# A change to a kernel

A Trainium2 kernel in Tile. Each change is traced through the code before it is run; then its result is given, and at the end why.

## The inputs

From the reference program:

~~~python
D_MODEL = 1024
BATCH = 1
SEQ = 2048
DEPTH = 1
N_MIXERS = 2
N_MEM = 256
MEM_HEADS = 4
MEM_HD = 64
SB_HEADS = 12
SB_HD = 64
SB_BLOCK = 128
HG_HEADS = 6
HG_DK = 128
HG_DV = 128
HG_CHUNK = 64
D_FF = 4 * D_MODEL
D_MIX = SB_HEADS * SB_HD + MEM_HEADS * MEM_HD
SB_PROJ = 3 * SB_HEADS * SB_HD + MEM_HEADS * MEM_HD
HG_PROJ = 2 * HG_HEADS * HG_DK + 2 * HG_HEADS * HG_DV + MEM_HEADS * MEM_HD
N_LAYERS_A = (DEPTH + N_MIXERS - 1) // N_MIXERS
N_LAYERS_B = (DEPTH + N_MIXERS - 2) // N_MIXERS
DN_ALPHA = (2 * DEPTH) ** 0.25
DN_BETA = (8 * DEPTH) ** -0.25
LN_EPS = 1e-5
RMS_EPS = 1e-6
kernel_name = "hybrid_stickbreak_hgrn2_memxattn_deepnorm"
_drawn_inputs = setup_inputs
def setup_inputs(seed: int = 0) -> dict:
    key = jax.random.key(seed)
    ks = jax.random.split(key, 16)
    d_hg = HG_HEADS * HG_DK
    nrm = jax.random.normal
    return {
        "x": nrm(ks[0], (BATCH, SEQ, D_MODEL), jnp.float32),
        "mem": nrm(ks[1], (BATCH, N_MEM, D_MODEL), jnp.float32),
        "w_in_sb": nrm(ks[2], (N_LAYERS_A, D_MODEL, SB_PROJ), jnp.float32) * D_MODEL ** -0.5,
        "w_in_hg": nrm(ks[3], (N_LAYERS_B, D_MODEL, HG_PROJ), jnp.float32) * D_MODEL ** -0.5,
        "w_mem_kv": nrm(ks[4], (DEPTH, D_MODEL, 2 * MEM_HEADS * MEM_HD), jnp.float32) * D_MODEL ** -0.5,
        "lower_bounds": 1.0 + 0.1 * nrm(ks[5], (DEPTH, d_hg), jnp.float32),
        "hg_norm_g": 1.0 + 0.05 * nrm(ks[6], (N_LAYERS_B, HG_HEADS * HG_DV), jnp.float32),
        "w_out": nrm(ks[7], (DEPTH, D_MIX, D_MODEL), jnp.float32) * (D_MIX ** -0.5 * DN_BETA),
        "ln_mix_g": 1.0 + 0.05 * nrm(ks[8], (DEPTH, D_MODEL), jnp.float32),
        "ln_mix_b": 0.02 * nrm(ks[9], (DEPTH, D_MODEL), jnp.float32),
        "w_up": nrm(ks[10], (DEPTH, D_MODEL, D_FF), jnp.float32) * D_MODEL ** -0.5,
        "w_down": nrm(ks[11], (DEPTH, D_FF, D_MODEL), jnp.float32) * (D_FF ** -0.5 * DN_BETA),
        "ln_ffn_g": 1.0 + 0.05 * nrm(ks[12], (DEPTH, D_MODEL), jnp.float32),
        "ln_ffn_b": 0.02 * nrm(ks[13], (DEPTH, D_MODEL), jnp.float32),
    }
def setup_inputs(seed=0):
    import zlib
    import numpy as np
    out = dict(_drawn_inputs(seed))
    spreads = {}
    factors = {'ln_mix_b': 2.728, 'ln_ffn_b': 2.755}
    for name, (base, spread) in spreads.items():
        noise = np.random.default_rng([zlib.crc32(name.encode()), seed]).standard_normal(out[name].shape)
        drawn = base * np.exp(spread * noise) if base else spread * noise
        out[name] = __import__('jax').numpy.asarray(drawn.astype(out[name].dtype))
    for name, factor in factors.items():
        out[name] = (out[name] * factor).astype(out[name].dtype)
    return out
~~~

## The kernel

This version passes the check below. Parts that the changes do not touch are left out, as marked.

~~~python
import math
from contextlib import ExitStack, nullcontext
import concourse.bass as bass
import concourse.tile as tile
from concourse import mybir
from concourse.masks import make_identity
from concourse._compat import with_exitstack
F32 = mybir.dt.float32
F16 = mybir.dt.float16
BF16 = mybir.dt.bfloat16
AF = mybir.ActivationFunctionType
ALU = mybir.AluOpType
AX = mybir.AxisListType
P = 128
C = 512
HD = 64
ALPHA = 2.0 ** 0.25
EPS = 1e-5
SX = 2.0 ** 5
SW = 2.0 ** 11
SP = 2.0 ** 14
SH = 2.0 ** 2
SD = 2.0 ** 12
ISQ = 1.0 / SW
SCORE = HD ** -0.5 / (SX * SX)
ISSUE = mybir.DependencyInfo(mybir.DependencyClass.NoSync, mybir.DependencyReason.DATA)
MASKED = -(2.0 ** 66)
@with_exitstack
def trunk_layer(ctx: ExitStack, tc: tile.TileContext, x, mem, w_in, w_kv, w_out,
                g1, b1, w_up, w_down, g2, b2, out):
    nc = tc.nc
    V, A, G, T = nc.vector, nc.scalar, nc.gpsimd, nc.tensor
    S, D = x.shape
    KT = D // P
    NM = mem.shape[0]
    NMB = NM // P
    MF = w_kv.shape[1] // 2
    SBW = (w_in.shape[1] - MF) // 3
    NP = SBW // P
    MP = MF // P
    NKO = w_out.shape[0] // P
    FF = w_up.shape[1]
    NF = FF // P
    NT = S // P
    NC = S // C
    TB = C // P
    NH = D // C
    HB = KT // 2
    sb = ctx.enter_context(tc.tile_pool(name="sb", bufs=1))
    banks = ExitStack()
    pools = {}
    def open_banks(**bufs):
        banks.close()
# ... lines 54 to 67 stand in the diff
        return pools["ps"].tile([P, C], F32, tag=tag, name=name, bufs=pools["bufs"][tag])
    free_banks = [("pj",)]
    bank_i = [0]
    def pst_any(name):
        bank_i[0] += 1
        return pst(free_banks[0][bank_i[0] % len(free_banks[0])], name)
    idf = sb.tile([P, P], F32, name="idf")
    make_identity(nc, idf)
    idb = sb.tile([P, P], BF16, name="idb")
    make_identity(nc, idb)
    mask = sb.tile([P, P], BF16, name="mask")
    G.memset(mask, MASKED)
    G.affine_select(out=mask, in_=mask, pattern=[[1, P]], compare_op=ALU.is_ge, fill=0.0,
# ... lines 81 to 90 stand in the diff
            V.tensor_copy(w[:, 0, :], src)
            G.tensor_tensor(w[:, 1, :], src, w[:, 0, :], ALU.subtract)
        else:
            A.activation(w[:, 0, :], src, AF.Copy, scale=scale)
            V.scalar_tensor_tensor(w[:, 1, :], src, scale, w[:, 0, :], ALU.mult, ALU.subtract)
# ... lines 96 to 126 stand in the diff
            V.scalar_tensor_tensor(lo, src, scale, hi, ALU.mult, ALU.subtract)
    xT = {}
    def make_xT(store, src_tiles, c, nm):
        for h in range(2):
            for j in range(2):
                t = sbt("X", [P, HB, C], F16, f"{nm}{j}{c}_{h}")
# ... lines 133 to 139 stand in the diff
    def xs(store, c, j, k, sl=slice(0, C)):
        return store[c, j, k][:, sl]
    PASSES = ((0, 0), (0, 1), (1, 0))
    def stack_pairs(dst_a, dst_b, t):
        nc.sync.dma_start(dst_a[0:HD], t[0:HD, 0, :])
        nc.sync.dma_start(dst_a[HD:P], t[0:HD, 1, :])
        nc.sync.dma_start(dst_b[0:HD], t[HD:P, 0, :])
        nc.sync.dma_start(dst_b[HD:P], t[HD:P, 1, :])
    mT = []
    kvm = []
    def mem_load():
        kvm.append(sbt("g", [P, 2, 2 * MP * NM], F16, "kvm"))
        memt = []
        for m in range(NMB):
            t = sbt("st", [P, D], F32, f"mem{m}")
            nc.sync.dma_start(t, mem[m * P:(m + 1) * P, :])
# ... lines 156 to 162 stand in the diff
                                memt[m][:, (2 * k2 + kk) * P:(2 * k2 + kk + 1) * P], idf)
            ptv = pt.rearrange("p (k m) -> p k m", m=NM)
            split_ps(mT[0][:, 2 * k2:2 * k2 + 2, :], mT[1][:, 2 * k2:2 * k2 + 2, :], ptv, SX)
    def km():
        return kvm[0][:, 0].rearrange("p (h m) -> p h m", m=NM)
# ... lines 168 to 173 stand in the diff
            for a, b in PASSES:
                T.matmul(pp[:, :NM], lhsT=wt[:, a, k, :], rhs=mT[b][:, k, :], start=n == 0, stop=n == 3 * KT - 1)
                n += 1
        t = sbt("tt", [P, 2, C], F16, f"kmt{hp}")
# ... lines 178 to 183 stand in the diff
            for k in range(KT):
                for a, b in PASSES:
                    T.matmul(pp[:, m * P:(m + 1) * P], lhsT=mT[b][:, k, m * P:(m + 1) * P], rhs=wt[:, a, k, :],
                             start=n == 0, stop=n == 3 * KT - 1)
                    n += 1
# ... lines 189 to 191 left out
    kv_work += [(mem_values, hp, MF + hp * P, f"wvm{hp}") for hp in range(MP)]
    def load_x(c):
        xtile = []
        for i in range(c * TB, (c + 1) * TB):
            t = sbt("g", [P, D], F32, f"x{i}")
# ... lines 197 to 271 stand in the diff
                    for h in range(2):
                        for j in range(2):
                            T.matmul(z[:, h * NM:(h + 1) * NM], lhsT=q[:, 2 * h + j, i * P:(i + 1) * P],
                                     rhs=km()[:, 2 * hp + h, :], start=j == 0, stop=j == 1)
                    zv = z.rearrange("p (h m) -> p h m", h=2)
                    mx = sb.tile([P, 2], F32, name="mx", bufs=4)
                    V.tensor_reduce(mx, zv, axis=AX.X, op=ALU.max)
                    nmx = sb.tile([P, 2], F32, name="nmx", bufs=4)
                    V.tensor_scalar(nmx, mx, -SCORE, None, ALU.mult)
                    e = sbt("et", [P, C], F32, f"em{hp}_{c}_{i}")
                    sm = sb.tile([P, 2], F32, name="sm", bufs=4)
                    for h in range(2):
                        A.activation(e[:, h * NM:(h + 1) * NM], zv[:, h, :], AF.Exp, bias=nmx[:, h:h + 1],
                                     scale=SCORE, accum_out=sm[:, h:h + 1])
                    rs = sb.tile([P, 2], F32, name="rs", bufs=4)
                    V.reciprocal(rs, sm)
# ... lines 288 to 294 stand in the diff
                            lambda h, j: pT[:, :, 2 * (h * NMB + m) + j, :], 0, m == 0, m == NMB - 1)
# ... lines 296 to 371 stand in the diff
            for n in range(NH):
                gb[nm, n] = tiles[n][k]
                nc.sync.dma_start(gb[nm, n], t[n * C:(n + 1) * C].rearrange("(o d) -> o d", o=1).broadcast_to([P, C]))
    def ln_stats(mv, r, name):
        st = sb.tile([P, NH, 6], F32, name="lnst", bufs=3)
        for n in range(NH):
            V.bn_stats(st[:, n, :], r[:, n * C:(n + 1) * C])
        V.bn_aggr(mv, st)
    def ln_rstd(mv, n, eps):
        ve = sb.tile([P, TB], F32, name="lnve", bufs=4)[:, :n]
        V.tensor_scalar(ve, mv[:, :, 1], eps, None, ALU.add)
        sd = sb.tile([P, TB], F32, name="lnsd", bufs=4)[:, :n]
        A.activation(sd, ve, AF.Sqrt)
        rs = sb.tile([P, TB], F32, name="lnrs", bufs=4)[:, :n]
        V.reciprocal(rs, sd)
        t = sb.tile([P, TB], F32, name="lnt", bufs=4)[:, :n]
        V.tensor_tensor(t, rs, rs, ALU.mult)
        V.tensor_tensor(t, t, ve, ALU.mult)
        V.tensor_scalar(t, t, -0.5, 1.5, ALU.mult, ALU.add)
        V.tensor_tensor(rs, rs, t, ALU.mult)
        return rs
    def ln_apply(r, mean, rstd, late):
        nb = sb.tile([P, 1], F32, name="lnnb", bufs=4)
        V.tensor_scalar(nb, mean, rstd, -1.0, ALU.mult, ALU.mult)
        A.activation(r, r, AF.Identity, bias=nb, scale=rstd)
        for n in range(NH):
# ... lines 398 to 450 stand in the diff
    A21, B12 = S1, T1
    def split_sb(hi, lo, src, scale):
        with early():
            A.activation(hi, src, AF.Copy, scale=scale)
            V.scalar_tensor_tensor(lo, src, scale, hi, ALU.mult, ALU.subtract)
    def left_operands(half, rows, bank, tiles):
        c0, c1 = 2 * half, 2 * half + 1
        for n, s in enumerate((A11, S2, S1, A12, S3, A22, S4)):
            nm = f"op{half}_{s}"
            if n % 2:
                tiles[s] = sbt("pw", [P, TB, 2 * HB, P], F16, nm)
            else:
                tiles[s] = [sbt("g", [P, TB, HB, P], F16, f"{nm}_{j}") for j in range(2)]
        def put(s, i, src):
            if isinstance(tiles[s], list):
                pt = pst(bank, f"ot{half}_{s}_{i}")
# ... lines 467 to 469 left out
                return
            t = sbt("p2", [P, 2, C], F16, f"ot{half}_{s}_{i}")
            split_sb(t[:, 0], t[:, 1], src, SX)
            with early():
# ... lines 474 to 480 stand in the diff
                V.tensor_tensor(tmp[1], tmp[0], a0[:, :C], ALU.subtract)
            put(S2, i, tmp[1])
            put(S1, i, tmp[0])
            put(A12, i, a0[:, C:])
# ... lines 485 to 495 left out
        def diff(x, y, n):
            t = view(sbt("p2", [P, C], F32, f"t{n}_{name}"))
            G.tensor_tensor(t, x, y, ALU.subtract)
            return t
# ... lines 500 to 504 left out
    def up(half, fp, ops, hl, wr, g, plain):
        nm = f"{half}_{fp}"
# ... lines 507 to 533 left out
        def activate(t, s, src=None):
            A.activation(t, t if src is None else src, AF.Relu, scale=math.sqrt(SH) / (SX * SW))
            if s is not None:
                A.activation(hl[s][:, g, 0, :], t, AF.Square)
            A.activation(t, t, AF.Square)
            if s is not None:
                V.tensor_tensor(hl[s][:, g, 1, :], t, hl[s][:, g, 0, :], ALU.subtract)
# ... lines 541 to 547 stand in the diff
            V.tensor_tensor(s2, s1, h11, ALU.subtract)
            put(S2, s2)
            V.tensor_tensor(h21, h11, h21, ALU.subtract)
            put(S3, h21)
            V.tensor_tensor(h12, h12, s2, ALU.subtract)
            put(S4, h12)
        ba = pst("bk", f"upa{nm}")
# ... lines 555 to 568 stand in the diff
        V.tensor_tensor(u3, bb, u1, ALU.add)
        V.tensor_tensor(u3, bc, u3, ALU.add)
        prod(bb, A22, rt4, False)
        V.tensor_tensor(u1, bb, u1, ALU.add)
# ... lines 573 to 588 left out
    def down(half, n, hl, wr, first, plain):
        c0, c1 = 2 * half, 2 * half + 1
        done = []
        def prod(i, bank, s, r, start):
            m = 0
            for g in range(n):
                for a, b in PASSES:
                    mm = T.matmul(bank, lhsT=hl[s][:, g, a, i * P:(i + 1) * P], rhs=wr[r][:, g, b, :],
                                  start=start and m == 0, stop=m == 3 * n - 1, skip_group_check=not start)
                    if plain and start and m == 0 and len(done) > 3:
                        tc.add_manual_dep(mm.ins, done[-4].ins.name, ISSUE, reason="bank by bank")
                    m += 1
            done.append(mm)
        def add(i, c, h, t, u):
            sl = acc[c * TB + i][:, h * C:(h + 1) * C]
            if first:
                V.scalar_tensor_tensor(sl, sl, ALPHA * SH * SD, t, ALU.mult, ALU.add)
            else:
                V.tensor_tensor(sl, sl, t, ALU.add)
            if u is not None:
                G.tensor_tensor(sl, sl, u, ALU.add)
# ... lines 610 to 619 left out
        for i0 in range(0, TB, 2):
            u1 = {}
# ... lines 622 to 628 left out
            for i in (i0, i0 + 1):
                nm = f"{half}_{i}"
                bb = pst("bk", f"dnb{nm}")
                bc = pst("bk", f"dnc{nm}")
                prod(i, bb, S2, T2, True)
                u2 = sbt("et", [P, C], F32, f"v2_{nm}")
# ... lines 635 to 641 stand in the diff
                add(i, c0, 1, bc, u2)
                prod(i, bb, A22, T4, False)
                add(i, c1, 0, bb, u1[i])
            yield
            yield
    def finish(tbs):
        n = len(tbs)
        mv = sb.tile([P, 2, 2], F32, name="mv2", bufs=3)[:, :n]
        for j, tb in enumerate(tbs):
            ln_stats(mv[:, j, :], acc[tb], f"f{tb}")
        rs = ln_rstd(mv, n, EPS * (SH * SD) ** 2)
        for j, tb in enumerate(tbs):
# ... lines 654 to 658 left out
            for h in range(NH):
                sl = a[:, h * C:(h + 1) * C]
# ... lines 661 to 663 left out
    def fill(units, n):
        while n > 0 and units:
            try:
                next(units[0])
                n -= 1
# ... lines 669 to 738 stand in the diff
            wr = [sbt("g", [P, GROUP, 2, C], F16, f"wr{half}_{f0}_{s}") for s in range(7)]
            last = fps[-1] == NFP - 1
            for g, fp in enumerate(fps):
                up(half, fp, ops, hl, wr, g, last)
# ... lines 743 to 748 left out
            work = down(half, len(fps), hl, wr, f0 == 0, last)
            behind = None
            if last and half + 1 < NC // 2:
                ops = {}
# ... lines 753 to 767 left out
_OUTS = [((1, 2048, 1024), 'float32')]
# ... lines 769 to 775 left out
    arrays, args = {}, []
# ... lines 777 to 780 left out
    for i, (shape, dtype) in enumerate(_OUTS):
# ... lines 782 to 786 left out
    got = tuple(r.results[0][f"out_{i}_dram"] for i in range(len(_OUTS)))
    return got[0]
~~~

## The check

Each version is built for the chip and then run in the instruction-level simulator with its race detector on. The run must end, and the outputs must be finite and agree with the reference within bounds. A version can fail by a data race, a semaphore race, a deadlock, NaN or inf, wrong values, a read of memory that it has not written, or a refusal by the build. The simulator fills memory that was never written with NaN and refuses most reads of bytes that still belong to an earlier tile. Tile gives a tile its slot at its first write; tiles of one tag take their slots in the order in which the code first writes them, while other ready work may be reordered; a deadlock over slots is found when the kernel is built.

## Change 1, to the kernel above

~~~diff
--- before.py
+++ after.py
@@ -54,14 +54,10 @@
         pools["ps"] = banks.enter_context(tc.tile_pool(name="ps", bufs=1, space=bass.MemoryType.PSUM))
         pools["bufs"] = bufs
     ctx.callback(banks.close)
-    open_banks(z=3, pt=2, av=1, pj=2)
+    open_banks(z=4, pt=1, av=1, pj=2)
     dr = ctx.enter_context(tc.tile_pool(name="dr", bufs=1, space=bass.MemoryType.DRAM))
-    DMA_ROWS = [(h, i) for h in range(2) for i in (0, 1, 2, 3)]
-    DMA_DIAG = [(h, 3) for h in range(2)]
-    DMA_MEM = [0, 1, 2, 3]
-    BY_FIRST = ((), (0, 2, 4, 6))
-    BY_LAST = ((), (0, 2, 4, 6))
-    BUFS = dict(X=16, g=15, st=3, ws=5, et=5, be=3, p2=6, tt=2, pw=3, g2=1)
+    DMA_DIAG = (3,)
+    BUFS = dict(X=16, g=15, st=3, ws=5, et=7, p2=6, tt=2, pw=4)
     def sbt(tag, shape, dt, name):
         return sb.tile(shape, dt, tag=tag, name=name, bufs=BUFS[tag])
     def pst(tag, name):
@@ -81,10 +77,17 @@
                     base=0, channel_multiplier=-1)
     zero = sb.tile([P, 1], F32, name="zero")
     V.memset(zero, 0.0)
-    NCT = 3
-    cts = [sb.tile([P, C], F32, name=f"ct{i}") for i in range(NCT)]
-    ct_i = [0]
     hot = [0]
+    clock = [None]
+    due = {}
+    def later(n, fn):
+        if clock[0] is None:
+            fn()
+        else:
+            due.setdefault(clock[0] + n, []).append(fn)
+    def run(work):
+        for _ in work:
+            pass
     def split_w(w, src, scale, on_pool):
         if on_pool:
             V.tensor_scalar(src, src, scale, None, ALU.mult)
@@ -96,31 +99,27 @@
         return w
     def early():
         return tc.high_priority() if hot[0] else nullcontext()
-    def load_cols(w, c0, name, on_pool=True):
-        s = sbt("st", [P, KT, P], F32, name + "s")
+    W = {}
+    def load_w(key, src, shape, n, tag="ws"):
+        s = sbt("st", shape, F32, f"s{key}")
+        w = sbt(tag, [P, 2, D], F16, f"w{key}")
+        W[key] = w
         with early():
-            nc.sync.dma_start(s, w[:, c0:c0 + P].rearrange("(k p) f -> p k f", p=P))
-            wt = split_w(sbt("ws", [P, 2, D], F16, name), s.rearrange("p k f -> p (k f)"), SW, on_pool)
-        return wt.rearrange("p j (k f) -> p j k f", f=P)
-    trail = []
-    pace = {}
-    def mark(ins, cost):
-        trail.append(((trail[-1][0] if trail else 0.0) + cost, ins))
-    def set_pace(total, lead):
-        pace.clear()
-        if trail and total:
-            pace.update(marks=list(trail), total=total, lead=lead, done=0.0, at=0)
-    def paced(ins, cost):
-        if not pace:
-            return
-        marks = pace["marks"]
-        want = (pace["done"] / pace["total"] - pace["lead"]) * marks[-1][0]
-        pace["done"] += cost
-        if want <= 0:
-            return
-        while pace["at"] + 1 < len(marks) and marks[pace["at"] + 1][0] <= want:
-            pace["at"] += 1
-        tc.add_manual_dep(ins.ins, marks[pace["at"]][1].ins.name, ISSUE, reason="paced")
+            nc.sync.dma_start(s, src)
+        flat = s if len(shape) == 2 else s.rearrange("p k f -> p (k f)")
+        def high():
+            with early():
+                V.tensor_scalar(flat, flat, SW, None, ALU.mult)
+                V.tensor_copy(w[:, 0, :], flat)
+                later(1, low)
+        def low():
+            with early():
+                G.tensor_tensor(w[:, 1, :], flat, w[:, 0, :], ALU.subtract)
+        later(n, high)
+    def load_cols(w, c0, key, n=5):
+        load_w(key, w[:, c0:c0 + P].rearrange("(k p) f -> p k f", p=P), [P, KT, P], n)
+    def cols(key):
+        return W[key].rearrange("p j (k f) -> p j k f", f=P)
     def split_ps(hi, lo, src, scale):
         with early():
             A.activation(hi, src, AF.Copy, scale=scale)
@@ -133,7 +132,7 @@
                 for k in range(HB):
                     store[c, j, h * HB + k] = t[:, k, :]
             for k in range(h * HB, (h + 1) * HB):
-                pt = pst("pt", f"xt{c}_{k}")
+                pt = pst(("pt", "z")[k % 2], f"xt{c}_{k}")
                 for i in range(TB):
                     T.transpose(pt[:, i * P:(i + 1) * P], src_tiles[i][:, k * P:(k + 1) * P], idf)
                 split_ps(store[c, 0, k], store[c, 1, k], pt, SX)
@@ -156,7 +155,7 @@
             memt.append(t)
         mT.extend(sbt("ws", [P, KT, NM], F16, f"mT{j}") for j in range(2))
         for k2 in range(KT // 2):
-            pt = pst("pt", f"mt{k2}")
+            pt = pst(("pt", "z")[k2 % 2], f"mt{k2}")
             for kk in range(2):
                 for m in range(NMB):
                     T.transpose(pt[:, kk * NM + m * P:kk * NM + (m + 1) * P],
@@ -168,6 +167,7 @@
     def vm():
         return kvm[0][:, 1].rearrange("p (m h j f) -> p m h j f", m=NMB, h=MP, j=2)
     def mem_keys(hp, wt):
+        wt = cols(wt)
         pp = pst_any(f"kmp{hp}")
         n = 0
         for k in range(KT):
@@ -178,6 +178,7 @@
         split_ps(t[:, 0, :NM], t[:, 1, :NM], pp[:, :NM], ISQ)
         stack_pairs(km()[:, 2 * hp, :], km()[:, 2 * hp + 1, :], t[:, :, :NM])
     def mem_values(hp, wt):
+        wt = cols(wt)
         pp = pst_any(f"vmp{hp}")
         for m in range(NMB):
             n = 0
@@ -197,75 +198,71 @@
             nc.sync.dma_start(t, x[i * P:(i + 1) * P, :])
             xtile.append(t)
         make_xT(xT, xtile, c, "xT")
-    def proj_cols(wt, c, name):
-        pp = pst_any(name)
+    def proj_cols(key, c, pp):
+        wt = cols(key)
         n = 0
         for a, b in PASSES:
             for k in range(KT):
-                mm = T.matmul(pp, lhsT=wt[:, a, k, :], rhs=xs(xT, c, b, k), start=n == 0, stop=n == 3 * KT - 1)
-                if k == 0:
-                    paced(mm, KT * C)
+                T.matmul(pp, lhsT=wt[:, a, k, :], rhs=xs(xT, c, b, k), start=n == 0, stop=n == 3 * KT - 1)
                 n += 1
-        return pp
-    def q_chunk(wt, c, name):
-        pp = proj_cols(wt, c, "p" + name)
-        t = sbt("tt", [P, 2, C], F16, "t" + name)
-        split_ps(t[:, 0, :], t[:, 1, :], pp, ISQ)
+                yield C
+    def q_chunk(key, c, name):
+        pp = pst_any("p" + name)
         q = sbt("g", [P, 4, C], F16, name)
-        for h in range(2):
-            for d in range(2):
-                nc.sync.dma_start(q[d * HD:(d + 1) * HD, 2 * h:2 * h + 2, :], t[h * HD:(h + 1) * HD, :, :])
-        return q
+        qq[name] = q
+        yield from proj_cols(key, c, pp)
+        def evict():
+            t = sbt("tt", [P, 2, C], F16, "t" + name)
+            split_ps(t[:, 0, :], t[:, 1, :], pp, ISQ)
+            later(1, lambda: move(t))
+        def move(t):
+            for h in range(2):
+                for d in range(2):
+                    nc.sync.dma_start(q[d * HD:(d + 1) * HD, 2 * h:2 * h + 2, :], t[h * HD:(h + 1) * HD, :, :])
+        later(1, evict)
     mix = [dr.tile([TB, P, NKO, 2, P], F16, name=f"mix{c}") for c in range(NC)]
     def store_mix(av, c, ko, name, end=None):
         t = sbt("p2", [P, TB, 2, P], F16, name)
         avv = av.rearrange("p (t n) -> p t n", n=P)
-        with tc.high_priority():
-            if end is None:
-                split_ps(t[:, :, 0, :], t[:, :, 1, :], avv, 1.0 / SP)
-            else:
-                o = sbt("be", [P, TB, P], F32, "o" + name)
-                V.scalar_tensor_tensor(o, avv, 1.0 / SP, end[:, :, None].broadcast_to([P, TB, P]), ALU.mult, ALU.add)
-                A.activation(t[:, :, 0, :], o, AF.Copy)
-                G.tensor_tensor(t[:, :, 1, :], o, t[:, :, 0, :], ALU.subtract)
-        nc.sync.dma_start(mix[c][:, :, ko, :, :].rearrange("t p j n -> p t j n"), t)
-    rows_done = [0]
-    rows_by = [BY_FIRST]
-    def weights_T(dst, w, name, by_dma):
+        def store():
+            nc.sync.dma_start(mix[c][:, :, ko, :, :].rearrange("t p j n -> p t j n"), t)
+        if end is None:
+            split_ps(t[:, :, 0, :], t[:, :, 1, :], avv, 1.0 / SP)
+            store()
+            return
+        o = sbt("et", [P, TB, P], F32, "o" + name)
+        V.scalar_tensor_tensor(o, avv, 1.0 / SP, end[:, :, None].broadcast_to([P, TB, P]), ALU.mult, ALU.add)
+        def high():
+            A.activation(t[:, :, 0, :], o, AF.Copy)
+            G.tensor_tensor(t[:, :, 1, :], o, t[:, :, 0, :], ALU.subtract)
+            later(1, store)
+        later(1, high)
+    def weights_T(dst, w, name, by_dma, low=None):
         n = w.shape[1] // P
+        src = w.rearrange("p (n s) -> p n s", s=P)
         if by_dma:
             t = sbt("p2", [P, 2 * TB, P], F16, name)
-            src = w.rearrange("p (n s) -> p n s", s=P)
-            to = t
-        else:
-            pt = pst("pt", "p" + name)
-            for i in range(n):
-                mark(T.transpose(pt[:, i * P:(i + 1) * P], w[:, i * P:(i + 1) * P], idf), 2 * P)
-            src = pt.rearrange("p (n s) -> p n s", s=P)[:, :n, :]
-            to = dst
-        hi, lo = to[:, 0:2 * n:2, :], to[:, 1:2 * n:2, :]
-        if by_dma:
-            r = rows_done[0] % 8
-            rows_done[0] += 1
-            if r in rows_by[0][0]:
-                V.tensor_copy(hi, src)
-            else:
-                A.activation(hi, src, AF.Copy)
-            (G if r in rows_by[0][1] else V).tensor_tensor(lo, src, hi, ALU.subtract)
-        else:
-            split_ps(hi, lo, src, 1.0)
-        if by_dma:
+            hi, lo = t[:, 0:2 * n:2, :], t[:, 1:2 * n:2, :]
+            A.activation(hi, src, AF.Copy)
+            (low or V).tensor_tensor(lo, src, hi, ALU.subtract)
             nc.sync.dma_start(dst[:, :2 * n, :], t[:, :2 * n, :].rearrange("p n s -> p (n s)"), transpose=True)
+            return
+        pt = pst("pt", "p" + name)
+        for i in range(n):
+            T.transpose(pt[:, i * P:(i + 1) * P], w[:, i * P:(i + 1) * P], idf)
+        ptv = pt.rearrange("p (n s) -> p n s", s=P)[:, :n, :]
+        later(1, lambda: split_ps(dst[:, 0:2 * n:2, :], dst[:, 1:2 * n:2, :], ptv, 1.0))
     def av_step(av, vv, pT, i0, first, last):
         for n, (a, b) in enumerate(PASSES):
             for h in range(2):
-                mark(T.matmul(av[h * HD:(h + 1) * HD, i0 * P:].rearrange("p (t n) -> p t n", n=P), lhsT=vv(h, a),
-                              rhs=pT(h, b)[:, i0:, :], start=first and n == 0, stop=last and n == 2), (C - i0 * P) / 2)
+                T.matmul(av[h * HD:(h + 1) * HD, i0 * P:].rearrange("p (t n) -> p t n", n=P), lhsT=vv(h, a),
+                         rhs=pT(h, b)[:, i0:, :], start=first and n == 0, stop=last and n == 2)
     def mem_attend():
         for hp in range(MP):
-            wt = load_cols(w_in, 3 * SBW + hp * P, f"wqm{hp}")
+            load_cols(w_in, 3 * SBW + hp * P, f"qm{hp}")
             for c in range(NC):
-                q = q_chunk(wt, c, f"qm{hp}_{c}")
+                run(q_chunk(f"qm{hp}", c, f"qm{hp}_{c}"))
+                q = qq[f"qm{hp}_{c}"]
                 pT = sbt("pw", [P, TB, 2 * TB, P], F16, f"pm{hp}_{c}")
                 for i in range(TB):
                     z = pst("z", f"zm{hp}_{c}_{i}")
@@ -288,7 +285,7 @@
                     for h in range(2):
                         V.tensor_scalar(e[:, h * NM:(h + 1) * NM], e[:, h * NM:(h + 1) * NM], rs[:, h:h + 1], SP,
                                         ALU.mult, ALU.mult)
-                    weights_T(pT[:, i], e[:, :C], f"w{hp}_{c}_{i}", i in DMA_MEM)
+                    weights_T(pT[:, i], e[:, :C], f"w{hp}_{c}_{i}", True)
                 av = pst("av", f"avm{hp}_{c}")
                 for m in range(NMB):
                     av_step(av, lambda h, j: vm()[:, m, hp, j, h * HD:(h + 1) * HD],
@@ -296,76 +293,152 @@
                 store_mix(av, c, NP + hp, f"mm{hp}_{c}")
                 yield
     kk, qq, vv, vend = {}, {}, {}, {}
-    def proj_v(p):
-        w = load_cols(w_in, 2 * SBW + p * P, f"wv{p}")
-        ends = sb.tile([P, NC * TB], F32, name="vend", bufs=3)
-        for c in range(NC):
-            if c % 2 == 0:
-                vv[p, c // 2] = sbt("g", [P, 2, 2, TB, P], F16, f"v{p}_{c}")
-            pp = proj_cols(w, c, f"vp{p}_{c}")
-            d = sbt("be", [P, C], F32, f"vd{p}_{c}")
-            ve = vend[p, c] = ends[:, c * TB:(c + 1) * TB]
-            with early():
-                V.tensor_scalar(ve, pp[:, P - 1::P], ISQ, None, ALU.mult)
-                A.activation(d, pp, AF.Copy)
-                t = sbt("tt", [P, 2, C], F16, f"vt{p}_{c}")
-                df = sbt("et", [P, C], F32, f"ve{p}_{c}")
-                V.tensor_tensor(df[:, 1:], d[:, :C - 1], d[:, 1:], ALU.subtract)
-                if c:
-                    V.scalar_tensor_tensor(df[:, 0:1], vend[p, c - 1][:, TB - 1:TB], SW, d[:, 0:1], ALU.mult, ALU.subtract)
-                else:
-                    V.tensor_scalar(df[:, 0:1], d[:, 0:1], -1.0, None, ALU.mult)
-                A.activation(t[:, 0, :], df, AF.Copy, scale=ISQ)
-                V.scalar_tensor_tensor(t[:, 1, :], df, ISQ, t[:, 0, :], ALU.mult, ALU.subtract)
-                nc.sync.dma_start(vv[p, c // 2][:, c % 2].rearrange("p j t n -> p (j t) n"),
-                                  t.rearrange("p j c -> p (j c)"), transpose=True)
-            yield
-    def proj_qk(p):
-        wk = load_cols(w_in, SBW + p * P, f"wk{p}")
-        wq = load_cols(w_in, p * P, f"wq{p}")
-        kk[p] = [sbt("g", [P, S], F16, f"k{p}_{h}") for h in range(2)]
-        for c in range(NC):
-            pp = proj_cols(wk, c, f"kp{p}_{c}")
+    def proj_v(p, c):
+        if c == 0:
+            vend[p] = sb.tile([P, NC * TB], F32, name="vend", bufs=3)
+        if c % 2 == 0:
+            vv[p, c // 2] = sbt("g", [P, 2, 2, TB, P], F16, f"v{p}_{c}")
+        ends, to = vend[p], vv[p, c // 2][:, c % 2]
+        pp = pst_any(f"vp{p}_{c}")
+        yield from proj_cols(f"v{p}", c, pp)
+        d = sbt("et", [P, C], F32, f"vd{p}_{c}")
+        df = sbt("et", [P, C], F32, f"ve{p}_{c}")
+        def copy():
+            A.activation(d, pp, AF.Copy)
+            V.tensor_scalar(ends[:, c * TB:(c + 1) * TB], pp[:, P - 1::P], ISQ, None, ALU.mult)
+            later(1, diff)
+        def diff():
+            V.tensor_tensor(df[:, 1:], d[:, :C - 1], d[:, 1:], ALU.subtract)
+            if c:
+                V.scalar_tensor_tensor(df[:, 0:1], ends[:, c * TB - 1:c * TB], SW, d[:, 0:1], ALU.mult, ALU.subtract)
+            else:
+                V.tensor_scalar(df[:, 0:1], d[:, 0:1], -1.0, None, ALU.mult)
+            later(1, high)
+        def high():
+            t = sbt("tt", [P, 2, C], F16, f"vt{p}_{c}")
+            A.activation(t[:, 0, :], df, AF.Copy, scale=ISQ)
+            later(1, lambda: low(t))
+        def low(t):
+            V.scalar_tensor_tensor(t[:, 1, :], df, ISQ, t[:, 0, :], ALU.mult, ALU.subtract)
+            nc.sync.dma_start(to.rearrange("p j t n -> p (j t) n"), t.rearrange("p j c -> p (j c)"), transpose=True)
+        later(1, copy)
+    def proj_k(p, c):
+        if c == 0:
+            kk[p] = [sbt("g", [P, S], F16, f"k{p}_{h}") for h in range(2)]
+        pp = pst_any(f"kp{p}_{c}")
+        yield from proj_cols(f"k{p}", c, pp)
+        def evict():
             t = sbt("tt", [P, 2, C], F16, f"kt{p}_{c}")
             split_ps(t[:, 0, :], t[:, 1, :], pp, ISQ)
-            stack_pairs(kk[p][0][:, c * C:(c + 1) * C], kk[p][1][:, c * C:(c + 1) * C], t)
-            yield
-            qq[p, c] = q_chunk(wq, c, f"q{p}_{c}")
-            yield
-    def attend(p, c):
-        av = pst("av", f"av{p}_{c}")
-        carry = None
-        for pc in range(c, -1, -1):
-            diag = pc == c
-            pT = [sbt("pw", [P, TB, 2 * TB, P], F16, f"w{p}_{c}_{pc}_{h}") for h in range(2)]
-            came, carry = carry, sb.tile([P, 2 * TB], F32, name="carry", bufs=3)
-            for h in range(2):
-                for i in range(TB):
-                    W = (i + 1) * P if diag else C
-                    nm = f"{p}_{c}_{pc}_{i}_{h}"
-                    z = pst("z", "z" + nm)
-                    for j in range(2):
-                        mark(T.matmul(z[:, :W], lhsT=qq[p, c][:, 2 * h + j, i * P:(i + 1) * P],
-                                      rhs=kk[p][h][:, pc * C:pc * C + W], start=j == 0,
-                                      stop=j == 1 and not diag), W)
-                    if diag:
-                        T.matmul(z[:, W - P:W], lhsT=idb, rhs=mask, start=False, stop=True)
-                    ct = cts[ct_i[0] % NCT]
-                    ct_i[0] += 1
-                    A.activation(ct[:, :W], z[:, :W], AF.Sigmoid, scale=-SCORE)
-                    et = sbt("et", [P, C], F32, "e" + nm)
-                    init = SP if diag else came[:, h * TB + i:h * TB + i + 1]
-                    V.tensor_tensor_scan(et[:, W - 1::-1], ct[:, W - 1::-1],
-                                         zero[:, 0:1].broadcast_to([P, W]), init, ALU.mult, ALU.add)
-                    if pc > 0:
-                        G.tensor_copy(carry[:, h * TB + i:h * TB + i + 1], et[:, 0:1])
-                    weights_T(pT[h][:, i], et[:, :W], "t" + nm,
-                              (h, i) in (DMA_DIAG if diag else DMA_ROWS))
-            for sblk in range(TB):
-                vt = vv[p, pc // 2]
-                av_step(av, lambda h, j: vt[:, pc % 2, j, sblk, h * HD:(h + 1) * HD], lambda h, j: pT[h][:, :, 2 * sblk + j, :],
-                        sblk if diag else 0, diag and sblk == 0, pc == 0 and sblk == TB - 1)
-        store_mix(av, c, p, f"m{p}_{c}", vend[p, c])
+            later(1, lambda: stack_pairs(kk[p][0][:, c * C:(c + 1) * C], kk[p][1][:, c * C:(c + 1) * C], t))
+        later(1, evict)
+    def proj_q(p, c):
+        yield from q_chunk(f"q{p}", c, f"q{p}_{c}")
+    class Score:
+        def __init__(self, p, c, pc, h, i):
+            self.p, self.c, self.pc, self.h, self.i = p, c, pc, h, i
+            self.diag = pc == c
+            self.W = (i + 1) * P if self.diag else C
+            self.name = f"{p}_{c}_{pc}_{i}_{h}"
+    def score(t):
+        t.z = pst("z", "z" + t.name)
+        for j in range(2):
+            T.matmul(t.z[:, :t.W], lhsT=qq[f"q{t.p}_{t.c}"][:, 2 * t.h + j, t.i * P:(t.i + 1) * P],
+                     rhs=kk[t.p][t.h][:, t.pc * C:t.pc * C + t.W], start=j == 0, stop=j == 1 and not t.diag)
+        if t.diag:
+            T.matmul(t.z[:, t.W - P:t.W], lhsT=idb, rhs=mask, start=False, stop=True)
+    def stay(t):
+        A.activation(t.z[:, :t.W], t.z[:, :t.W], AF.Sigmoid, scale=-SCORE)
+    carries = {}
+    def scan(t):
+        at = t.h * TB + t.i
+        if at == 0:
+            carries[t.p, t.c, t.pc] = sb.tile([P, 2 * TB], F32, name="carry", bufs=3)
+        t.e = sbt("et", [P, C], F32, "e" + t.name)
+        init = SP if t.diag else carries[t.p, t.c, t.pc + 1][:, at:at + 1]
+        V.tensor_tensor_scan(t.e[:, t.W - 1::-1], t.z[:, t.W - 1::-1], zero[:, 0:1].broadcast_to([P, t.W]), init,
+                             ALU.mult, ALU.add)
+        if t.pc > 0:
+            V.tensor_copy(carries[t.p, t.c, t.pc][:, at:at + 1], t.e[:, 0:1])
+    weights = {}
+    def spread(t):
+        key = t.p, t.c, t.pc, t.h
+        if t.i == 0:
+            weights[key] = sbt("pw", [P, TB, 2 * TB, P], F16, f"w{t.p}_{t.c}_{t.pc}_{t.h}")
+        weights_T(weights[key][:, t.i], t.e[:, :t.W], "t" + t.name, not t.diag or t.i in DMA_DIAG, G)
+    sums = {}
+    def gather(p, c, pc, sblk):
+        if pc == c and sblk == 0:
+            sums[p, c] = pst("av", f"av{p}_{c}")
+        vt = vv[p, pc // 2]
+        av_step(sums[p, c], lambda h, j: vt[:, pc % 2, j, sblk, h * HD:(h + 1) * HD],
+                lambda h, j: weights[p, c, pc, h][:, :, 2 * sblk + j, :],
+                sblk if pc == c else 0, pc == c and sblk == 0, pc == 0 and sblk == TB - 1)
+        if pc == 0 and sblk == TB - 1:
+            later(2, lambda: store_mix(sums[p, c], c, p, f"m{p}_{c}", vend[p][:, c * TB:(c + 1) * TB]))
+    AHEAD = 2
+    BEHIND = 3
+    def attention(blocks, plan):
+        tiles = [Score(p, c, pc, h, i) for p, c in blocks for pc in range(c, -1, -1) for h in range(2)
+                 for i in range(TB)]
+        first = nc.cur_bb.bb.instructions[-1] if nc.cur_bb.bb.instructions else None
+        bounds, at = [], 0
+        for p, c in blocks:
+            bounds.append((at, at + (c + 1) * 2 * TB))
+            at = bounds[-1][1]
+        work, spent, total, block = None, 0, 0, -1
+        N = len(tiles)
+        for n in range(-AHEAD, N + BEHIND + 4):
+            clock[0] = n
+            if 0 <= n < N and block + 1 < len(blocks) and n == bounds[block + 1][0]:
+                if work is not None:
+                    run(work)
+                block += 1
+                end, units = plan.get(blocks[block], (1.0, []))
+                total, spent = sum(k for k, _ in units), 0
+                weight = [t.W for t in tiles[bounds[block][0]:bounds[block][1]]]
+                full = sum(weight) * end
+                work = (cost for _, u in units for cost in u())
+            for fn in due.pop(n, []):
+                fn()
+            if n + AHEAD < N:
+                score(tiles[n + AHEAD])
+            if 0 <= n + 1 < N:
+                stay(tiles[n + 1])
+            if 0 <= n < N:
+                scan(tiles[n])
+            if 0 <= n - 1 < N:
+                t = tiles[n - 1]
+                spread(t)
+                if t.h == 1 and t.i == TB - 1:
+                    for sblk in range(TB):
+                        later(BEHIND + sblk // 2, lambda t=t, sblk=sblk: gather(t.p, t.c, t.pc, sblk))
+            if work is not None:
+                so_far = sum(weight[:n + 1 - bounds[block][0]]) if n < N else full
+                while spent < total * min(1.0, so_far / full):
+                    cost = next(work, None)
+                    if cost is None:
+                        spent = total
+                        break
+                    spent += cost
+                if n >= N:
+                    run(work)
+        n += 1
+        while due:
+            clock[0] = n
+            for fn in due.pop(n, []):
+                fn()
+            n += 1
+        clock[0] = None
+        ins = nc.cur_bb.bb.instructions
+        last = {}
+        on = first is None
+        for i in ins:
+            if on and i.engine in ENGINES:
+                if i.engine in last:
+                    tc.add_manual_dep(i, last[i.engine].name, ISSUE, reason="in order")
+                last[i.engine] = i
+            on = on or i is first
     gb = {}
     def load_gb(g, b, tiles):
         for nm, t, k in (("g", g, 0), ("b", b, 1)):
@@ -398,53 +471,53 @@
             sl = r[:, n * C:(n + 1) * C]
             G.tensor_tensor(sl, sl, gb["g", n], ALU.mult)
             (G if late > n else V).tensor_tensor(sl, sl, gb["b", n], ALU.add)
-    wo = []
-    def load_wout():
-        for k in range(NKO):
-            s = sbt("st", [P, D], F32, f"wo{k}s")
-            nc.sync.dma_start(s, w_out[k * P:(k + 1) * P, :])
-            w = sbt("X", [P, 2, D], F16, f"wo{k}")
-            wo.append(split_w(w, s, SW, True))
     acc = {}
     x1 = dr.tile([NT, P, D], F32, name="x1")
-    def out_proj_load(tb):
+    mixed = {}
+    moments = {}
+    def out_proj_load(tb, tag="st"):
         c, i = divmod(tb, TB)
-        mt = sbt("ws", [P, NKO, 2, P], F16, f"mx{tb}")
+        mt = sbt(tag, [P, NKO, 2, P], F16, f"mx{tb}")
         nc.sync.dma_start(mt, mix[c][i])
+        mixed[tb] = mt
         acc[tb] = sbt("X" if tb < NT // 2 else "g", [P, D], F32, f"acc{tb}")
         nc.sync.dma_start(acc[tb], x[tb * P:(tb + 1) * P, :])
-        return mt
-    def out_proj(c, loaded=None):
-        mv = sb.tile([P, TB, 2], F32, name="mv", bufs=2)
-        for i in range(TB):
-            tb = c * TB + i
-            mt = loaded[i] if loaded else out_proj_load(tb)
-            a = acc[tb]
-            for n in range(NH):
-                pp = pst_any(f"op{tb}_{n}")
-                m = 0
-                for ka, kb in PASSES:
-                    for k in range(NKO):
-                        mm = T.matmul(pp, lhsT=mt[:, k, ka, :], rhs=wo[k][:, kb, n * C:(n + 1) * C],
-                                      start=m == 0, stop=m == 3 * NKO - 1)
-                        if k == 0:
-                            paced(mm, NKO * C)
-                        m += 1
-                sl = a[:, n * C:(n + 1) * C]
-                with early():
-                    V.scalar_tensor_tensor(sl, sl, ALPHA * SX * SW, pp, ALU.mult, ALU.add)
-            ln_stats(mv[:, i, :], a, f"s{tb}")
-            yield
-        rs = ln_rstd(mv, TB, EPS * (SX * SW) ** 2)
-        for i in range(TB):
-            tb = c * TB + i
-            ln_apply(acc[tb], mv[:, i, 0:1], rs[:, i:i + 1], 0)
-            if tb >= NT // 2:
-                nc.sync.dma_start(x1[tb], acc[tb])
+    def out_proj(tb, n):
+        c, i = divmod(tb, TB)
+        mt, a = mixed[tb], acc[tb]
+        pp = pst_any(f"op{tb}_{n}")
+        m = 0
+        for ka, kb in PASSES:
+            for k in range(NKO):
+                T.matmul(pp, lhsT=mt[:, k, ka, :], rhs=W[f"o{k}"][:, kb, n * C:(n + 1) * C],
+                         start=m == 0, stop=m == 3 * NKO - 1)
+                m += 1
+                yield C
+        def add():
+            sl = a[:, n * C:(n + 1) * C]
+            with early():
+                V.scalar_tensor_tensor(sl, sl, ALPHA * SX * SW, pp, ALU.mult, ALU.add)
+            if n == NH - 1:
+                later(1, stats)
+        def stats():
+            if i == 0:
+                moments[c] = sb.tile([P, TB, 2], F32, name="mv", bufs=2)
+            ln_stats(moments[c][:, i, :], a, f"s{tb}")
+            if i == TB - 1:
+                later(1, norm)
+        def norm():
+            rs = ln_rstd(moments[c], TB, EPS * (SX * SW) ** 2)
+            for j in range(TB):
+                later(1 + 2 * j, lambda j=j: apply(j, rs))
+        def apply(j, rs):
+            t = c * TB + j
+            ln_apply(acc[t], moments[c][:, j, 0:1], rs[:, j:j + 1], 0)
+            if t >= NT // 2:
+                nc.sync.dma_start(x1[t], acc[t])
+        later(1, add)
     GROUP = 2
     LEAD = 0.1
     SINGLE = 2
-    LEAD2 = -0.1
     NFP = FF // (2 * P)
     A11, A12, A22, S1, S2, S3, S4 = range(7)
     B11, B21, B22, T1, T2, T3, T4 = range(7)
@@ -474,7 +547,7 @@
                 nc.sync.dma_start(tiles[s][:, i], t.rearrange("p j c -> p (j c)"), transpose=True)
         for i in range(TB):
             a0, a1 = rows(c0, i), rows(c1, i)
-            tmp = [sbt(tag, [P, C], F32, f"os{half}_{i}_{n}") for n, tag in enumerate(("be", "et", "be", "et"))]
+            tmp = [sbt(tag, [P, C], F32, f"os{half}_{i}_{n}") for n, tag in enumerate(("et",) * 4)]
             put(A11, i, a0[:, :C])
             with early():
                 V.tensor_tensor(tmp[0], a1[:, :C], a1[:, C:], ALU.add)
@@ -541,7 +614,7 @@
         def put(s, t):
             split_sb(hl[s][:, g, 0, :], hl[s][:, g, 1, :], t, 1.0)
         def sums(h11, h12, h21, h22):
-            s1 = sbt("be", [P, C], F32, f"s1_{nm}")
+            s1 = sbt("et", [P, C], F32, f"s1_{nm}")
             V.tensor_tensor(s1, h21, h22, ALU.add)
             put(S1, s1)
             s2 = sbt("et", [P, C], F32, f"s2_{nm}")
@@ -555,14 +628,14 @@
         bb = pst("bk", f"upb{nm}")
         bc = pst("bk", f"upc{nm}")
         prod(ba, A11, r11, True)
-        u1 = sbt("be", [P, C], F32, f"u1_{nm}")
+        u1 = sbt("et", [P, C], F32, f"u1_{nm}")
         A.activation(u1, ba, AF.Copy)
         prod(bb, S2, rt2, True)
         u2 = sbt("et", [P, C], F32, f"u2_{nm}")
         V.tensor_tensor(u2, bb, u1, ALU.add)
         prod(bc, S1, rt1, True)
         prod(ba, A12, r21, False)
-        h11 = sbt("be", [P, C], F32, f"r_{nm}")
+        h11 = sbt("et", [P, C], F32, f"r_{nm}")
         activate(h11, A11, ba)
         prod(bb, S3, rt3, False)
         u3 = sbt("et", [P, C], F32, f"u3_{nm}")
@@ -635,7 +708,7 @@
                 V.tensor_tensor(u2, bb, u1[i], ALU.add)
                 prod(i, bc, S1, T1, True)
                 prod(i, bb, S3, T3, False)
-                u3 = sbt("be", [P, C], F32, f"v3_{nm}")
+                u3 = sbt("et", [P, C], F32, f"v3_{nm}")
                 V.tensor_tensor(u3, bb, u1[i], ALU.add)
                 add(i, c1, 1, bc, u3)
                 prod(i, bc, S4, B22, False)
@@ -669,70 +742,117 @@
             except StopIteration:
                 units.pop(0)
     UNIT = 3 * KT * C
-    last = [NP - 2, NP - 1]
-    DQ = 1
-    LEAD1 = 0.3
-    gens = {f"q{p}": proj_qk(p) for p in range(NP)}
-    gens.update({f"v{p}": proj_v(p) for p in range(NP)})
-    gens["mem"] = mem_attend()
-    MEM0 = (3, 2, 1, 1)
-    MEM1 = (0, 0, 0, 1)
-    PLAN = ((("v1", 4), ("q1", 8)), (("v2", 4), ("q2", 8)), (("v3", 4), ("q3", 8)),
-            (("v4", 4), ("v5", 4), ("q4", 2 * DQ), ("q5", 2 * DQ)))
-    def go_along(plan, lead):
-        hot[0] = 1
-        set_pace(sum(n for k, n in plan) * UNIT, lead)
-        for k, n in plan:
-            fill([gens[k]], n)
-        pace.clear()
-        hot[0] = 0
+    ENGINES = {e.engine for e in (V, A, G, T, nc.sync)}
+    def unit(fn, *args):
+        return UNIT, lambda: fn(*args)
+    def once(fn, *args):
+        def go():
+            fn(*args)
+            return iter(())
+        return 0, go
+    def qkv_load(p, what):
+        return once(load_cols, w_in, {"q": 0, "k": SBW, "v": 2 * SBW}[what] + p * P, f"{what}{p}")
+    def out_load(k):
+        return once(load_w, f"o{k}", w_out[k * P:(k + 1) * P, :], [P, D], 5, "X")
+    def out_units(tbs):
+        units = []
+        for tb in tbs:
+            units += [once(out_proj_load, tb), unit(out_proj, tb - 1, 0), unit(out_proj, tb - 1, 1)]
+        return units
     mem_load()
     for c in range(NC):
         if c < len(kv_work):
             fn, hp, c0, nm = kv_work[c]
-            fn(hp, load_cols(w_kv, c0, nm))
+            load_cols(w_kv, c0, nm)
+            fn(hp, nm)
         load_x(c)
+    for k, what in enumerate("vkq"):
+        load_cols(w_in, (2 * SBW, SBW, 0)[k], f"{what}0")
+    members = mem_attend()
+    for c in range(NC):
+        for fn in (proj_v, proj_k, proj_q):
+            run(fn(0, c))
+        for _ in range(2):
+            next(members, None)
+    for what in "vkq":
+        load_cols(w_in, {"q": 0, "k": SBW, "v": 2 * SBW}[what] + P, f"{what}1")
+    blocks = [(p, c) for p in range(NP - 2) for c in range(NC)]
+    blocks += [(p, c) for c in range(NC) for p in (NP - 2, NP - 1)]
+    plan = {}
     for p in range(NP - 2):
-        trail.clear()
-        for c in range(NC):
-            if p == 0:
-                fill([gens["v0"]], 1)
-                fill([gens["q0"]], 2)
-                fill([gens["mem"]], MEM0[c])
-            attend(p, c)
-            if p == 0:
-                fill([gens["mem"]], MEM1[c])
-        go_along(PLAN[p], LEAD)
-    gbt = [sbt("ws", [P, D], F32, f"gb1_{n}") for n in range(NH)]
-    load_gb(g1, b1, [(t[:, :C], t[:, C:]) for t in gbt])
-    load_wout()
-    rows_by[0] = BY_LAST
-    trail.clear()
-    for c in range(NC):
-        if c >= DQ:
-            go_along([(f"q{p}", 2) for p in last], LEAD1)
-        for p in last:
-            attend(p, c)
+        if p < NP - 3:
+            units = [unit(proj_v, p + 1, c) for c in range(NC)]
+            units += [unit(fn, p + 1, c) for c in range(NC) for fn in (proj_k, proj_q)]
+            if p < NP - 4:
+                loads = [qkv_load(p + 2, w) for w in "vkq"]
+            else:
+                loads = [qkv_load(p + 2, "v"), qkv_load(p + 3, "v")]
+        else:
+            units = [unit(proj_v, q, c) for q in (p + 1, p + 2) for c in range(NC)]
+            units += [unit(fn, q, 0) for q in (p + 1, p + 2) for fn in (proj_k, proj_q)]
+            loads = []
+            units[4:4] = [qkv_load(p + 1, "k"), qkv_load(p + 1, "q")]
+            units[8:8] = [qkv_load(p + 2, "k"), qkv_load(p + 2, "q")]
+        for k, load in enumerate(loads):
+            units.insert(len(units) - len(loads) + k, load)
+        for c, n in zip(range(NC), (1, 3, 4, 4)):
+            take, got = [], 0
+            while units and (got < n or units[0][0] == 0):
+                got += units[0][0] > 0
+                take.append(units.pop(0))
+            plan[p, c] = (1.0 if c < NC - 1 else 0.8, take)
+    a, b = NP - 2, NP - 1
+    def kq(p, c):
+        return [unit(fn, p, c) for fn in (proj_k, proj_q)]
+    def gamma():
+        gbt = [sbt("ws", [P, D], F32, f"gb1_{n}") for n in range(NH)]
+        load_gb(g1, b1, [(t[:, :C], t[:, C:]) for t in gbt])
+    outs = {c: [[once(out_proj_load, tb), unit(out_proj, tb, 0), unit(out_proj, tb, 1)]
+                for tb in range(c * TB, (c + 1) * TB)] for c in range(NC - 1)}
+    flat = []
+    for c in range(NC - 1):
+        for load, u0, u1 in outs[c]:
+            flat.append([load, u0, u1])
+    seq = []
+    for j, (load, u0, u1) in enumerate(flat):
+        ahead = [flat[j + 1][0]] if j + 1 < len(flat) else []
+        seq += ([load] if j == 0 else []) + ahead + [u0, u1]
+    def take(n):
+        got, out = 0, []
+        while seq and (got < n or seq[0][0] == 0):
+            got += seq[0][0] > 0
+            out.append(seq.pop(0))
+        return out
+    def among(units, k):
+        return [u for j, unit in enumerate(units) for u in (unit, out_load(k + j))]
+    plan[a, 0] = (0.7, among(kq(a, 1), 0))
+    plan[b, 0] = (0.7, among(kq(b, 1), 2))
+    plan[a, 1] = (0.8, among(kq(a, 2), 4))
+    plan[b, 1] = (0.8, among(kq(b, 2), 6))
+    plan[a, 2] = (0.8, kq(a, 3) + take(4))
+    plan[b, 2] = (0.8, kq(b, 3) + [once(gamma)] + take(4))
+    plan[a, 3] = (1.0, take(8))
+    plan[b, 3] = (0.9, take(8))
+    attention(blocks, plan)
+    ops = {}
     hot[0] = 1
-    set_pace((NC - 1) * TB * NH * 3 * NKO * C, LEAD2)
-    for c in range(NC - 1):
-        fill([out_proj(c)], 99)
-    pace.clear()
-    loaded = [out_proj_load((NC - 1) * TB + i) for i in range(TB)]
-    ops = {}
+    for i in range(TB):
+        out_proj_load((NC - 1) * TB + i, "ws")
     fill([left_operands(0, lambda c, i: acc[c * TB + i], "pt", ops)], 99)
     hot[0] = 0
     free_banks[0] = ("pj", "z")
-    fill([out_proj(NC - 1, loaded)], 99)
+    for i in range(TB):
+        for n in range(NH):
+            run(out_proj((NC - 1) * TB + i, n))
     open_banks(bk=8)
-    gtt = sbt("g2", [P, C], F32, "gb2")
+    gbs = sbt("pw", [P, 4, C], F32, "gb2")
     def x1_rows(c, i):
         t = sbt("st", [P, D], F32, f"xr{c}_{i}")
         nc.sync.dma_start(t, x1[c * TB + i])
         return t
     for half in range(NC // 2):
         if half == 0:
-            load_gb(g2, b2, [(cts[0][:, :C], cts[1][:, :C]), (cts[2][:, :C], gtt)])
+            load_gb(g2, b2, [(gbs[:, 0], gbs[:, 1]), (gbs[:, 2], gbs[:, 3])])
         for f0 in range(0, NFP, GROUP):
             fps = range(f0, min(f0 + GROUP, NFP))
             hl = [sbt("X", [P, GROUP, 2, C], F16, f"hl{half}_{f0}_{s}") for s in range(7)]
~~~

### Trace

1. Hunks in order.
 - PSUM: `open_banks(z=4, pt=1, av=1, pj=2)`. `BUFS` drops `be` and `g2`; et is 7, pw is 4.
 - `cts` removed; `later`, `due`, `clock`, `run` added.
 - `load_cols` becomes `load_w` with `W[key]` and deferred `high`/`low`; `mark`/`paced` are gone.
 - `make_xT` and `mem_load` alternate pt and z. Projections become generators with deferred evictions.
 - `store_mix` and `weights_T` are deferred; `o` moves to et.
 - `attend` becomes `Score`/`score`/`stay`/`scan`/`spread`/`gather`, driven by `attention`, which adds same-engine edges.
 - `out_proj` works per half row; mx tiles move to st, `o{k}` weights to X.
 - FFN be tiles move to et; `gbs` goes in pw.
 - Driver: `plan`, `blocks`.

2. Space. PSUM: 4+1+1+2 = 8 banks. SBUF per partition: removed be 3×2 KiB, cts 3×2 KiB, g2 2 KiB = 14 KiB; added et 2×2 KiB and pw 1×8 KiB = 12 KiB. The total falls.

3. Operands. `stay` has ScalarE write fp32 in place in `t.z`; the Trainium skill's PSUM page allows 4-byte writes from ScalarE. `scan` reads `t.z` (PSUM) and `zero` (SBUF): one PSUM tensor input, within VectorE's limit. GpSimd gets only et and p2 tiles, all SBUF. A ScalarE write leaves has_written alone, but the next z tile's matmul has `start=j == 0`. Legal.

4. Pipeline by hand. At step n: due callbacks, `score(n+2)`, `stay(n+1)`, `scan(n)`, `spread(n-1)`. When `scan(n)` is emitted, z holds n, n+1, n+2: 3 of 4. At n=-2 only `score(0)` is emitted; at n=N, `spread(N-1)`. Order of writers: matmul, sigmoid, scan, spread; each read follows its write.

5. The edges `tc.add_manual_dep(i, last[i.engine].name, ...)` fix each engine to code order. Can that deadlock over slots? All edges point backwards, so a cycle needs a tile first written before the code's last access to a tile whose slot it needs. Each tag is therefore counted as live in code order.
 - pt: transposes in `spread` at step m, `split_ps` first in step m+1, next transposes later in m+1. One suffices.
 - av: with e the first step after a block, gathers run at e+3 and e+4, `store_mix` at e+6; the next block's first gather is at e+11. One suffices.
 - pw: a block's pair is read until e+4; the next pair starts at e+1 and e+5, the one after at e+9. At most 4.
 - pj: an eviction comes one step after a unit's end. A last unit's code after its final `yield` may run only at the block boundary n, giving eviction at n+1 while the next unit opens the second bank. No unit completes in one step. 2 hold.
 - et: e spans two steps, d two, df three, `o` two; staggered, under 7.
 - tt: t lives two steps and units end several steps apart. 2 hold.

6. Is a weight used before `high` is emitted, five steps after its load? For p=0, 12 units and 3 loads: inserts at indices 9, 11, 13 give k2, Lv, q2, Lk, k3, Lq, q3 in block (0,3). Its weight is 20+96 = 116 in units of P, times 0.8 is 92.8; Lq comes near 69.6, about tile 20, with `low` at 26 of 32. v2 is first used in (1,0). For p=2, v4 and v5 precede k3 and q3. For p=3, the k4/q4 loads fall at the end of c=1 and are used in c=3. Closed by `units.insert(...)` and, for p=3, by `units[4:4] = ...` and `units[8:8] = ...`.

7. The tightest load is `o7`. `among(kq(b, 2), 6)` puts it after the last unit of (b,1), so it runs at the boundary to (a,2): `high` at offset 5, `low` at 6. In (a,2) six units share 84×0.8 = 67.2; the first two take 22.4. Cumulative weight is 20 after tile 7 and 24 after tile 8, so `out_proj` starts at offset 8. The write precedes the read.

8. Is q written before its score? q(a,1) ends plan[a,0]; its tail runs at the boundary, offset 8, `evict` at 9, `move` at 10. The first score of (a,1) is at offset 16-2 = 14. q(b,0) is the last unit of (3,3): `move` at offset 2 of (a,0), score at 6. `qq[name] = q` uses `q{p}_{c}`, the name `score` looks up. Closed.

9. Weight slots. ws in (0,3): k1, q1, v2, k2, q2 = 5 of 5 (v1 ended in c=1). In (3,2): v5, k4, q4, k5, q5 = 5. `gamma` follows the last projection. st: loads last six steps, and mx holds two because the list order is L(j+1), then units of j.

10. g in (3,3): kk3 2, vv3 2, q3_3 1, vv4 and vv5 4, kk4 and kk5 4, q4_0 and q5_0 2 = 15 of 15. q5_0 is in fact written after q3_3's last score. Later acc8..11 join kk4/kk5, vv4/vv5 and two q tiles: 14. X: o0..3 take xT[0], o4..7 take xT[1] after `kq(b,1)`; `take(4)` in (a,2) loads acc0..3 only, into xT[2]; acc4 follows `kq(b,3)`, the last reader of xT[3]. 16 of 16.

11. DRAM mix. Out-projection of c=2 loads tb 8 in (a,3) after six of its eight units, about tile 24; the c=2 store from (b,2) is emitted near offset 8. c=0 rows are read in (a,2), after (b,0). The moments, `gb` (set by `gamma` before u3 in (b,2)) and `rs` precede `apply`. Takes 4+4+8+8 = 24 units cover 12 row blocks. `while due` drains the rest before `left_operands`.

12. Other lifetimes. vend has 3 buffers: at p=3, vend3, 4, 5. carry: pc and pc+1 only, 2 of 3. `gbs` in pw: the operands use n = 1, 3, 5, three tiles, plus gbs = 4. Four mx tiles in ws beside two gamma tiles exceed 5, but mx15's slot frees when tb 12's matmuls end, and those do not need mx15; no in-order edges apply there.

13. FFN et. Printed lines allocate u1, u2, h11, u3, s1, s2: six of 7. `left_operands` takes four. Lines 573-588 and 622-628 are left out; any allocation there is not visible. The printed `down` lines allocate u2 and u3.

14. Edge loop: `on = on or i is first`. If identity failed, no edges would be added, which loses only ordering for speed; data edges and slots remain Tile's.

15. Weighing. No fault follows from the printed lines. The riskiest new access is the out-projection's read of `o7`, written two steps before by `later(1, low)`; the 22.4 units of k and q work in `kq(a, 3)` close it. The exact-fit slot counts of g, X and ws hold. Remaining risk lies in the builder's treatment of the edges and in left-out lines. The forecast is a pass.

Verdict before the run: it passes the check (chance of passing: 77 in 100).

### Result

The version passed the check. It also gave the right result on a Trainium2 chip.

## Why change 1 passed

A near version deadlocked:

~~~text
DeadlockException: Deadlock detected!
Tile mx1_9556 (needed by I-9557, InstDMACopy from kernel.py::479) is waiting for a slot of tag 'st' of pool 'sb' (bufs=3); all of that tag's slots are held by mx0_9552, so6_9473, so7_9549.
Tile z5_1_0_3_1_9648 (needed by I-9649, InstMatmult from kernel.py::346) is waiting for a slot of tag 'z' of pool 'ps' (bufs=4); all of that tag's slots are held by z5_1_0_0_1_9565, z5_1_0_1_1_9601, z5_1_0_2_1_9631, z5_1_0_3_0_9532.
If the tiles on a line above must be live at the same time, raise bufs= for their tag or give some of them another tag.
  line 902, in kernel: with _tile.TileContext(nc, schedule_with_timeline_sim=True) as tc:
~~~

From that version to this one:

~~~diff
--- before.py
+++ after.py
@@ -422,4 +422,6 @@
                         break
                     spent += cost
+                if n >= N:
+                    run(work)
         n += 1
         while due:
@@ -827,6 +829,6 @@
     plan[b, 0] = (0.7, among(kq(b, 1), 2))
     plan[a, 1] = (0.8, among(kq(a, 2), 4))
-    plan[b, 1] = (0.8, among(kq(b, 2), 6) + take(1))
-    plan[a, 2] = (0.8, kq(a, 3) + take(3))
+    plan[b, 1] = (0.8, among(kq(b, 2), 6))
+    plan[a, 2] = (0.8, kq(a, 3) + take(4))
     plan[b, 2] = (0.8, kq(b, 3) + [once(gamma)] + take(4))
     plan[a, 3] = (1.0, take(8))
~~~

The easiest place to break is the hand-over from loading the output weights to the output projection: both use tag `st`, with `st=3`, and `attention` pins every engine to code order.

`load_w` frees a staging tile only after `low`, six steps after the load. Here plan[b, 1] holds only `among(kq(b, 2), 6)`. so6 is loaded at offset 8 and its `low` comes at 14. so7 is loaded at the boundary to (a, 2), with `low` at offset 6. `kq(a, 3) + take(4)` opens mx0 and mx1 at offset 8, when both staging tiles are freed.

The near version had `+ take(1)` in plan[b, 1], which brings two loads and one unit. Three units then share 41.6: so6 is loaded at offset 6, with `low` at 12, while so7, mx0 and mx1 come at offset 9. That is the message: mx1 waits on mx0, so6 and so7. The held z slots are those of tiles 11 to 14 of the block, so the vector queue has done `scan` of tile 10 and not of tile 11. Between those two scans the code gives it only so6's `high`, due at offset 11. Likely the copy into o6 there waits: acc1 has the same tag `X` and an earlier first write, and its load stands behind mx1 on the in-order sync queue. Then `low` never frees so6.

The other differing line, `if n >= N: run(work)`, resumes the last unit past its final `yield`, so that `later(1, add)` is registered. Its absence alone was not run.

The slot rule comes from the message and the stated check; the order comes from the code.

The trace in hindsight. Step 7 decided it: so7's `low` at offset 6, the projection from offset 8, recounted and right. Step 9's "mx holds two" gives the other half, but never adds so6 and so7 to the same three `st` slots, which is the near version's failure.

Step 3 is false in "GpSimd gets only et and p2 tiles": `low` in `load_w` gives it an `st` tile and a `ws` or `X` tile, and `ln_apply` gives it `acc`. All are SBUF, so legality holds.

Step 1 is false in that the `o{k}` weights move to X: the old `wo{k}` tiles already had tag `X`. Nothing rests on it.

Step 11 credits `while due` without the final `run(work)` that registers the last `add`.

Step 13 rested on left-out lines; the pass settles that, and the exact-fit counts of steps 9 and 10, for this build.

To carry over. When a hand-made schedule defers the last read of a staging tile and pins each engine to code order, count that tag's live tiles at the step where a new user of the tag begins, and check that the last unit's code after its final `yield` still runs.
